# A change to a kernel

A Trainium2 kernel in raw Bass. Each change is traced through the code before it is run; then its result is given, and at the end why.

## The inputs

From the reference program:

~~~python
D_MODEL = 1024
BATCH = 1
SEQ = 256
DEPTH = 4
GRID_W = 64
CTX_LEN = 256
N_MIXERS = 3
Q_BLOCK = 128
ROPE_THETA = 10000.0
EPS = 1e-6
NEG_INF = -1e30
CONV_WIDTH = 3
N_MOD = 6
A_HEADS = 8
A_KV_HEADS = 2
A_HEAD_DIM = D_MODEL // A_HEADS
FILTER_BANDS = 16
FILTER_EMB_DIM = 1 + 2 * FILTER_BANDS
FILTER_WIDTH = 64
FILTER_SIN_FREQ = 1.0
DECAY_TARGET = 1e-2
DECAY_FAST_PCT = 0.3
DECAY_SLOW_PCT = 1.5
C_HEADS = 16
C_KV_HEADS = 2
C_HEAD_DIM = D_MODEL // C_HEADS
WINDOW = 128
D_FF = 2816
N_A = (DEPTH + 2) // 3
N_B = (DEPTH + 1) // 3
N_C = DEPTH // 3
kernel_name = "hybrid_interleaved_dit_ctx_prefix"
_drawn_inputs = setup_inputs
def setup_inputs(seed: int = 0) -> dict:
    key = jax.random.key(seed)
    ks = iter(jax.random.split(key, 40))
    def nrm(shape, scale=1.0):
        return jax.random.normal(next(ks), shape, jnp.float32) * scale
    d = D_MODEL
    a_cols = (A_HEADS + 2 * A_KV_HEADS) * A_HEAD_DIM
    c_cols = (C_HEADS + 2 * C_KV_HEADS) * C_HEAD_DIM
    return {
        'x': nrm((BATCH, SEQ, d)),
        'c': nrm((BATCH, d)),
        'ctx': nrm((BATCH, CTX_LEN, d)),
        'c_ctx': nrm((d,)),
        'mod_w': nrm((DEPTH, d, N_MOD * d), d ** -0.5),
        'mod_b': nrm((DEPTH, N_MOD * d), 0.02),
        'norm_g': 1.0 + nrm((DEPTH, 4, d), 0.05),
        'ffn_w_up': nrm((DEPTH, d, 2 * D_FF), d ** -0.5),
        'ffn_conv_w': nrm((DEPTH, CONV_WIDTH, D_FF), CONV_WIDTH ** -0.5),
        'ffn_conv_b': nrm((DEPTH, D_FF), 0.02),
        'ffn_w_down': nrm((DEPTH, D_FF, d), D_FF ** -0.5),
        'a_w_qkv': nrm((N_A, d, a_cols), d ** -0.5),
        'a_q_gain': 1.0 + nrm((N_A, A_HEAD_DIM), 0.05),
        'a_k_gain': 1.0 + nrm((N_A, A_HEAD_DIM), 0.05),
        'a_w_out': nrm((N_A, A_HEADS * A_HEAD_DIM, d), (A_HEADS * A_HEAD_DIM) ** -0.5),
        'b_w_in': nrm((N_B, d, 3 * d), d ** -0.5),
        'b_b_in': nrm((N_B, 3 * d), 0.02),
        'b_conv_w': nrm((N_B, CONV_WIDTH, 3 * d), CONV_WIDTH ** -0.5),
        'b_conv_b': nrm((N_B, 3 * d), 0.02),
        'b_f_w1': nrm((N_B, FILTER_EMB_DIM, FILTER_WIDTH), FILTER_EMB_DIM ** -0.5),
        'b_f_b1': nrm((N_B, FILTER_WIDTH), 0.1),
        'b_f_w2': nrm((N_B, FILTER_WIDTH, FILTER_WIDTH), FILTER_WIDTH ** -0.5),
        'b_f_b2': nrm((N_B, FILTER_WIDTH), 0.1),
        'b_f_w3': nrm((N_B, FILTER_WIDTH, FILTER_WIDTH), FILTER_WIDTH ** -0.5),
        'b_f_b3': nrm((N_B, FILTER_WIDTH), 0.1),
        'b_f_w4': nrm((N_B, FILTER_WIDTH, 2 * d), FILTER_WIDTH ** -0.5),
        'b_skip': nrm((N_B, d)),
        'b_w_out': nrm((N_B, d, d), d ** -0.5),
        'b_b_out': nrm((N_B, d), 0.02),
        'c_w_qkv': nrm((N_C, d, c_cols), d ** -0.5),
        'c_b_qkv': nrm((N_C, c_cols), 0.02),
        'c_sink': nrm((N_C, C_HEADS)),
        'c_w_out': nrm((N_C, C_HEADS * C_HEAD_DIM, d), (C_HEADS * C_HEAD_DIM) ** -0.5),
        'c_b_out': nrm((N_C, d), 0.02),
    }
def setup_inputs(seed=0):
    import zlib
    import numpy as np
    out = dict(_drawn_inputs(seed))
    spreads = {}
    factors = {'ffn_conv_b': 4.547,
     'a_q_gain': 4.871,
     'a_k_gain': 4.345,
     'b_b_in': 3.776,
     'b_conv_b': 4.085,
     'b_b_out': 23.629,
     'c_b_qkv': 4.864,
     'c_sink': 8.0,
     'c_b_out': 4.963}
    for name, (base, spread) in spreads.items():
        noise = np.random.default_rng([zlib.crc32(name.encode()), seed]).standard_normal(out[name].shape)
        drawn = base * np.exp(spread * noise) if base else spread * noise
        out[name] = jnp.asarray(drawn.astype(out[name].dtype))
    for name, factor in factors.items():
        out[name] = (out[name] * factor).astype(out[name].dtype)
    return out
~~~

## The kernel

This version passes the check below. Parts that the changes do not touch are left out, as marked.

~~~python
import math
from contextlib import ExitStack
import numpy as np
import concourse.bass as bass
from concourse import mybir
F32 = mybir.dt.float32
F32R = mybir.dt.float32r
ALU = mybir.AluOpType
ACT = mybir.ActivationFunctionType
AX = mybir.AxisListType
P = 128
D = 1024
KT = D // P
SEQ = 256
CTX = 256
TOK = SEQ + CTX
DEPTH = 4
# ... lines 18 to 21 left out
TW = 256
A_HEADS, A_KV, A_DH = 8, 2, 128
C_HEADS, C_KV, C_DH = 16, 2, 64
FEMB, FW = 33, 64
NMOD = 6
# ... lines 27 to 39 left out
TILES = []
# ... lines 41 to 135 left out
def build(nc, a, out):
    es = ExitStack()
    with es:
        def sem(name):
            return es.enter_context(nc.semaphore(name))
# ... lines 141 to 144 left out
        def place(name, shape, dt=F32, at=None):
            n = -(-4 * math.prod(shape[1:]) // 32) * 32
            off = cur[0] if at is None else at
            if at is None:
                cur[0] += n
                assert cur[0] <= base + 4 * slab_words, (name, cur[0] - base, 4 * slab_words)
            return nc.alloc_sbuf_tensor_at(name, shape, dt, offset=off)
        H = place("h", [P, KT, TOK])
        U_AT = cur[0]
        UH = place("u_hi", [P, KT, TOK], F32R)
        UL = place("u_lo", [P, KT, TOK], F32R)
        M0 = cur[0]
        MH = place("mid_hi", [P, FM, TOK], F32R)
        ML = place("mid_lo", [P, FM, TOK], F32R)
        M_END = cur[0]
        W_AT = cur[0]
        RAW = place("w_raw", [P, 3, KT * TW])
        WL = place("w_lo", [P, 3, KT * TW], F32R, at=W_AT)
        WH = place("w_hi", [P, 3, KT * TW], F32R)
        SQ_AT = cur[0]
        SQ = place("squares", [P, 2, TOK])
        CV = place("conv", [P, 2, TOK])
        MR = place("mod_raw", [P, 2, 4, TW])
        MA_AT = cur[0]
        MA = place("mod_acc", [P, 2, 2, TW])
        par = place("par", [P, NPAR * P])
        ident_t = place("ident", [P, P + 3])
        ones = place("ones", [P, P])
        S2 = place("silu_c", [P, KT, 32])
        SQA = place("square_sum", [P, TOK])
        modv = place("modv", [P, 2, NMOD * KT])
        coef = place("coef", [P, 2, 4, KT])
        small = place("small", [P, 6, 5, 2])
# ... lines 178 to 188 stand in the diff
                at = M0 + off if off is not None else at
                n = 4 * math.prod(shape[1:])
                assert at + n <= M_END, name
                got.append(place(name, shape, at=at))
                at += n
            return got
        OM, TC = region(("o_mixer", [P, KT, TOK], 0), ("normed", [P, KT, TOK], None))
# ... lines 196 to 206 left out
        YS, VX, IF = region(("y_spec", [P, 2, 4, 512], 4 * (16 * TOK + 5 * D + 12 * P)),
                            ("x1v_tok", [P, 2, 2, 512], None), ("idft", [P, 4, SEQ], None))
        MG = [place(f"mod_unit{s}", [P, KT, TW], at=U_AT + 8 * D * s) for s in range(4)]
        MG += region(*((f"mod_unit{s}", [P, KT, TW], 8 * D * (s - 4)) for s in range(4, 8)))
        MG += region(*((f"mod_unit{s}", [P, KT, TW], 4 * (20 * TOK + ROPE_COLS) + 8 * D * (s - 8)) for s in range(8, 11)))
        FA = place("f_act", [P, 2, SEQ], at=SQ_AT)
        FT = place("f_arg", [P, 2, SEQ], at=SQ_AT + 8 * SEQ)
        VC = place("v_conv", [P, 2, TOK], at=MA_AT)
# ... lines 215 to 220 left out
        modp = es.enter_context(nc.psum_tensor("modp", [P, 512], F32))
        hi2 = es.enter_context(nc.psum_tensor("hi2", [P, 2, 512], F32))
        bank = [lo4[:, 0, :], lo4[:, 1, :], lo4[:, 2, :], lo4[:, 3, :], stat[:, :], modp[:, :], hi2[:, 0, :], hi2[:, 1, :]]
        raw_in = [sem("raw_in0"), sem("raw_in1"), sem("raw_in2")]
        hi_ready, lo_ready, tile_done = sem("hi_ready"), sem("lo_ready"), sem("tile_done")
        mod_in = [sem("mod_in0"), sem("mod_in1")]
        mod_step, mod_reduced, mod_final = sem("mod_step"), sem("mod_reduced"), sem("mod_final")
        rows_in, rows_clear, const_in, x_in, tab_in = (sem("rows_in"), sem("rows_clear"), sem("const_in"),
                                                       sem("x_in"), sem("tab_in"))
        start_in = sem("start_in")
        consts_set, par_turned, par_ready, silu_ready = (sem("consts_set"), sem("par_turned"), sem("par_ready"),
                                                         sem("silu_ready"))
# ... lines 233 to 239 stand in the diff
        o_ready = sem("o_ready")
        tap0, tap1, conv_done, silu_done = sem("tap0"), sem("tap1"), sem("conv_done"), sem("silu_done")
        mf_ready, mh_ready, ml_ready = sem("mf_ready"), sem("mh_ready"), sem("ml_ready")
        out_turned, out_copied, out_stored = sem("out_turned"), sem("out_copied"), sem("out_stored")
        q_evac, q_sq, q_turned, q_root, q_cos, q_roped = (sem("q_evac"), sem("q_sq"), sem("q_turned"), sem("q_root"),
                                                          sem("q_cos"), sem("q_roped"))
        v_turned, v_ready = sem("v_turned"), sem("v_ready")
        s_ready, s_max, s_exp, s_norm, sink_set = (sem("s_ready"), sem("s_max"), sem("s_exp"), sem("s_norm"),
                                                   sem("sink_set"))
        p_turned, p_evac, pv_done, ao_hi, ao_lo = (sem("p_turned"), sem("p_evac"), sem("pv_done"), sem("ao_hi"),
                                                   sem("ao_lo"))
        z_evac, z_tap, z_conv = sem("z_evac"), sem("z_tap"), sem("z_conv")
        f_mm, f_arg, f_sin, f_h, f_spec, f_sev = (sem("f_mm"), sem("f_arg"), sem("f_sin"), sem("f_h"), sem("f_spec"),
                                                  sem("f_sev"))
        c_turned, c_vt_act, c_vt_dve, c_fwd, c_prod, c_y = (sem("c_turned"), sem("c_vt_act"), sem("c_vt_dve"),
                                                            sem("c_fwd"), sem("c_prod"), sem("c_y"))
        c_inv, c_skip, c_gated, c_hi, c_lo = sem("c_inv"), sem("c_skip"), sem("c_gated"), sem("c_hi"), sem("c_lo")
        dve_chain = sem("dve_chain")
        NL = [TOK if i < DEPTH - 1 else SEQ for i in range(DEPTH)]
        def col(name, r, n=1):
            return par[:, ROW0[name] + r:ROW0[name] + r + n]
        ATT = [i for i in range(DEPTH) if KIND[i] != 1]
        EV = {i: 12 if KIND[i] == 0 else 10 for i in ATT}
        HEADS = {i: A_HEADS if KIND[i] == 0 else C_HEADS for i in ATT}
        KINDS = {i: 3 if NL[i] == TOK else 2 for i in ATT}
# ... lines 265 to 300 left out
        def q_square(j):
            return (SQ, KD)[j % 4 // 2][:, j % 2, :]
# ... lines 303 to 306 left out
        def roped(i, h):
            q, k = (h, 8 + 4 * h // A_HEADS // 2) if KIND[i] == 0 else (h // 2, 8 + 2 * h // C_HEADS)
            return turns_ahead(i) + max(TURNS[i].index(q), TURNS[i].index(k)) + 1
        OV = [NL[k // 2] // SEQ for k in range(2 * DEPTH)]
        UV = [2 if k % 2 == 0 else OV[k] for k in range(2 * DEPTH)]
        U0 = [KT * sum(UV[:k]) for k in range(2 * DEPTH)]
# ... lines 313 to 318 stand in the diff
            SQH[k] = len(USED)
            for v in range(UV[k]):
# ... lines 321 to 332 stand in the diff
            return (r, 16) if r < 8 else (8 + (r - 8) % 3, 16 * ((r - 8) // 3 + 1))
        UNITS = {t: list(range(4 * t, 4 * t + 4)) for t in range(2, 6)}
        UNIT_LOADS = {0: [11, 12, 13], 1: [14, 15, 16], 2: [17, 18, 19], 3: [20, 21, 22], 4: [23]}
        MODS = {}
        k = MOD0
        for i in range(DEPTH - 1):
# ... lines 339 to 360 left out
        def _(sp):
# ... lines 362 to 365 left out
            def raw(n):
                if n >= NT:
                    return
                name, j, r0, nr, c0, w = TILES[n]
# ... lines 370 to 414 left out
        def _(pe):
            mm = nc.tensor.matmul
            def reduce_mod(k):
# ... lines 418 to 423 left out
                for v in range(2):
                    for cc in range(2):
                        at = v * NMOD * KT + (r // 2) * 2 + cc
                        last = mm(modp[:, at:at + 1], MA[:, k // 2 % 2, v, cc * P:(cc + 1) * P], ones[:, 0:1],
                                  start=True, stop=True)
                last.then_inc(mod_reduced, 1)
            turning = []
            def unit_rows(r):
# ... lines 432 to 435 left out
                for k in range(KT):
                    j = 32 * (k % 4)
                    last = mm(modp[j:j + 32, TW:2 * TW], S2[:, k, :], MG[s][:, k, :], start=(k < 4), stop=(k >= 4))
                last.then_inc(group_done, 1)
                turning.append(r)
            def unit_cols():
# ... lines 442 to 445 left out
                for cc in range(2):
                    c = 2 * r + cc
                    last = mm(modp[:, c:c + NMOD * KT + 1:NMOD * KT], MROW[:, r % 2, cc * P:(cc + 1) * P], pick,
                              start=True, stop=True)
                last.then_inc(group_cols, 1)
            def tile(n, q, N, hi, lo, first, last, kt0=0, arrive=None, s0=0, done=True, after=None):
# ... lines 452 to 458 left out
                for k in range(nr):
                    if arrive:
                        arrive(kt0 + k)
                    for m in range(w // P):
                        o = bank[b0 + m][:, s0:N]
                        c = slice(m * P, (m + 1) * P)
                        x, y = hi[:, kt0 + k, s0:N], lo[:, kt0 + k, s0:N]
                        mm(o, h3[:, k, c], x, start=(first and k == 0), stop=False)
                        mm(o, h3[:, k, c], y, start=False, stop=False)
                        ins = mm(o, l3[:, k, c], x, start=False, stop=(last and k == nr - 1))
                    if after:
                        after(k)
# ... lines 471 to 476 left out
                if done:
                    ins.then_inc(tile_done, 1)
                    for x in END.get(n, []):
                        reduce_mod(x)
            def first_tiles(n, q, sub, widths):
# ... lines 482 to 506 stand in the diff
                last = nc.tensor.transpose(bank[6 + t // 4][:, (t % 4) * P:(t % 4 + 1) * P], PR[:, t, :], ident)
            last.then_inc(par_turned, 1)
            pe.wait_ge(x_in, 64)
            for c in range(KT):
                if c >= 4:
                    pe.wait_ge(h_loaded, c - 3)
                for t in range(4):
                    last = nc.tensor.transpose(bank[c % 4][:, t * P:(t + 1) * P], XR[:, t, c * P:(c + 1) * P], ident)
                last.then_inc(x_turned, 1)
            pe.wait_ge(consts_set, 1)
            pe.wait_ge(par_ready, 2)
            u_norm(0)
            pe.wait_ge(silu_ready, 1)
# ... lines 520 to 525 stand in the diff
                if j >= 2:
                    pe.wait_ge(q_roped, g - 1)
                if j == 0 and i > 0:
                    pe.wait_ge(mod_final, i + 2)
                if j == 0:
                    pe.wait_ge(*((tab_in, TAB_AT[i]) if i else (start_in, 32)))
                pe.wait_ge(q_evac, evacuated(i, r))
                if KIND[i] == 0:
                    if r == 9 or r == 0 and i == 0:
                        pe.wait_ge(q_root, norms_ahead(i) + (1 if r == 9 else 2))
                    if r < 8:
                        for b in range(NL[i] // P):
                            mm(bank[4][:, 4 * r + b:4 * r + b + 1], q_square(j)[:, b * P:(b + 1) * P], ones[:, 0:1],
                               start=True, stop=True)
                    else:
                        mm(bank[QSUM(i)], ones[:, :], q_square(j), start=True, stop=True)
# ... lines 542 to 545 left out
                else:
                    mm(bank[4 + r % 2], rope_mat(1 + 2 * (r - 8)), QK[:, 8, :], start=True, stop=True)
                    src, mat = QK[:, 8, 0:SEQ], rope_mat(2 + 2 * (r - 8))
                mm(bank[6 + j % 2][:, 0:SEQ], mat, src, start=True, stop=True).then_inc(q_turned, 1)
            def turn_v(i, j):
                pe.wait_ge(q_evac, ahead(EV, i) + EV[i])
                src = QK[:, EV[i] - VCH[i] + j, :]
                for t in range(4):
                    last = nc.tensor.transpose(o_bank(i, j)[:, t * P:(t + 1) * P], src[:, t * P:(t + 1) * P], ident)
                last.then_inc(v_turned, 1)
            def scores(i, xs):
# ... lines 557 to 569 left out
                for b in range(subs):
                    for x in xs:
# ... lines 572 to 577 left out
                        if t < 2:
                            ins = mm(s_bank(x), q[:, t * P:(t + 1) * P], k, start=True, stop=True)
                        else:
                            ins = mm(s_bank(x)[:, b * CTX:(b + 1) * CTX], q[:, SEQ + b * P:SEQ + (b + 1) * P],
                                     k[:, SEQ:TOK], start=True, stop=True)
                        if b == subs - 1:
                            ins.then_inc(s_ready, 1)
            def attention(i, issued):
                G, A = ahead(NH, i), KIND[i] == 0
                KN, W = KINDS[i], STEP[i]
                part = HEADS[i] // 2
                def turn(x):
# ... lines 590 to 596 left out
                    for kt in range(4 if t < 2 else 2):
                        for b in range(1 if t < 2 else 2):
                            at = kt * (1 if t < 2 else 2) + b
                            src = kt * P if t < 2 else (CTX if A else CTX + 4) * b + kt * P
                            last = nc.tensor.transpose(t_bank(i, x)[:, at * P:(at + 1) * P], p[:, src:src + P], ident)
                    last.then_inc(p_turned, 1)
                def pv(g, piece):
# ... lines 604 to 612 left out
                    for u in range(2):
                        kt = 2 + u if piece == 2 else 2 * piece + u
                        for h in heads:
# ... lines 616 to 618 left out
                            if A:
                                last = mm(o_bank(i, g)[:, s], VT[:, kt, kv * P:(kv + 1) * P], src,
                                          start=(kt == 0 or piece == 2 and u == 0), stop=(kt == 3))
                            else:
                                e = C_DH * (h % 2)
                                last = mm(o_bank(i, g)[e:e + C_DH, s], VT[:, kt, kv * C_DH:(kv + 1) * C_DH], src,
# ... lines 625 to 638 left out
            def filter_stage(t):
# ... lines 640 to 659 left out
                else:
                    pe.wait_ge(f_h, 4)
                    for x in range(2 * (t - 7), 2 * (t - 7) + 2):
# ... lines 663 to 667 left out
                        for kt in range(2):
                            last = mm(bank[6 + x % 2], DF[:, kt, blk * P:(blk + 1) * P], src[:, kt, hf * 512:(hf + 1) * 512],
                                      start=(kt == 0), stop=(kt == 1))
                        last.then_inc(f_spec, 1)
            def long_conv():
                def turn(w):
# ... lines 674 to 680 left out
                    for tt in range(2):
                        for c in range(4):
                            last = nc.tensor.transpose(bank[4 + tt][:, c * P:(c + 1) * P],
                                                       XV[:, 4 * hf + c, st * SEQ + tt * P:st * SEQ + (tt + 1) * P], ident)
                    last.then_inc(c_turned, 1)
                def forward(w):
# ... lines 687 to 692 left out
                    for j in range(4):
                        for tt in range(2):
                            last = mm(bank[j], DF[:, tt, j * P:(j + 1) * P], VX[:, w % 2, tt, :],
                                      start=(tt == 0), stop=(tt == 1))
                    last.then_inc(c_fwd, 1)
                def inverse(w):
# ... lines 699 to 704 left out
                    for c in range(4):
                        for j in range(4):
                            last = mm(bank[6 + c // 2][:, (c % 2) * SEQ:(c % 2 + 1) * SEQ], YS[:, w % 2, j, c * P:(c + 1) * P],
                                      IF[:, j, :], start=(j == 0), stop=(j == 3))
                    last.then_inc(c_inv, 1)
# ... lines 710 to 718 left out
            for i in range(DEPTH):
                N = NL[i]
# ... lines 721 to 732 left out
                else:
                    first_tiles(n0, q0, 2 * i, (N, TOK))
                    issued = 0 if KIND[i] == 2 else 3 if i == 0 else 4
                    def after(k, i=i, t=0, issued=issued):
# ... lines 737 to 741 left out
                    for t in range(2, 6):
                        tile(n0 + t, q0 + t, TOK if t == 5 else N, UH, UL, True, True,
                             after=lambda k, t=t, after=after: after(k, t=t))
# ... lines 745 to 753 left out
                for t in range(4):
                    tile(n0 + t, q0 + t, N, UH, UL, True, True, arrive=arrive if t == 0 else None)
# ... lines 756 to 758 left out
                first_tiles(n0, q0, 2 * i + 1, (N, N))
                for t in range(2, FM):
                    tile(n0 + t, q0 + t, N, UH, UL, True, True)
                n0, q0 = FIRST["down", i], PAIR0["down", i]
                for t in range(12):
                    pair, third = divmod(t, 3)
                    tile(n0 + t, q0 + pair, N, MH, ML, third == 0, third == 2, kt0=8 * third,
                         arrive=(lambda k, b=i * FM: pe.wait_ge(ml_ready, b + k + 1)) if pair == 0 else None)
                o_norm(2 * i + 1)
            for x in range(4):
# ... lines 769 to 775 stand in the diff
        def _(act):
            f = nc.scalar.activation
            def hi(n):
                if n >= NT:
                    return
                words = TILES[n][3] * TILES[n][5]
                act.wait_ge(raw_in[n % 3], 16 * (n // 3 + 1))
                f(WH[:, n % 3, 0:words], RAW[:, n % 3, 0:words], ACT.Copy).then_inc(hi_ready, 1)
            def square(s, src, N, **kw):
                if s >= 2:
                    act.wait_ge(*USED[s - 2])
                f(SQ[:, s % 2, 0:N], src, ACT.Square, **kw).then_inc(sq_ready, 1)
            def root(s, src, dst):
                act.wait_ge(stat_step, s)
# ... lines 790 to 796 stand in the diff
                    for c in range(KT):
# ... lines 798 to 806 stand in the diff
                    act.wait_ge(group_cols, r - 1)
                f(MROW[:, r % 2, :], modp[:, TW:2 * TW], ACT.Copy).then_inc(group_rows, 1)
            def pre_norm(k):
                if k > 0:
                    norm_sums(k)
                shift = 3 * KT * (k % 2)
                for v in range(UV[k]):
                    s = slice(v * SEQ, (v + 1) * SEQ)
                    for c in range(KT):
                        act.wait_ge(un_ready, U0[k] + KT * v + c + 1)
                        b = modv[:, v, shift + c:shift + c + 1]
                        f(UH[:, c, s], TC[:, c, s], ACT.Identity, bias=b).then_inc(uh_ready, 1)
            def o_chunks(k, t, q, dst, N, bias):
# ... lines 820 to 822 left out
                for m in range(2):
                    square(SQO[k] + 2 * t + m, bank[2 * (q % 2) + m][:, 0:N], N, **arg(m))
                if t == 3:
                    o_root(k)
                for m in range(2):
                    f(dst[:, 2 * t + m, 0:N], bank[2 * (q % 2) + m][:, 0:N], fn, **arg(m)).then_inc(o_ready, 1)
# ... lines 829 to 835 left out
            for c in range(KT):
                act.wait_ge(x_turned, c + 1)
                f(H[:, c, :], bank[c % 4], ACT.Copy).then_inc(h_loaded, 1)
# ... lines 839 to 843 left out
            def exps(i, x):
                G, A = ahead(NH, i), KIND[i] == 0
# ... lines 846 to 853 left out
                if t < 2:
# ... lines 855 to 858 left out
                    last = f(dst, src, ACT.Exp, scale=sc, bias=sl[:, 1, 0:1], accum_out=sl[:, 2, 0:1])
                else:
                    for b in range(2):
# ... lines 862 to 867 left out
                        last = f(dst, src, ACT.Exp, scale=sc, bias=sl[:, 1, b:b + 1], accum_out=sl[:, 2, b:b + 1])
                last.then_inc(s_exp, 1)
            def attention_in(i):
                n0, q0, A = FIRST["in", i], PAIR0["in", i], KIND[i] == 0
                def q_norm(r):
                    act.wait_ge(q_turned, turns_ahead(i) + TURNS[i].index(r) + 1)
                    if r == 7:
                        nb = NL[i] // P
# ... lines 876 to 881 left out
                def evac(t):
                    b0 = 2 * ((q0 + t) % 2)
                    for m, c in enumerate(CH[i][t]):
                        if A and c < 10:
                            N = NL[i] if c < 8 else TOK
# ... lines 887 to 915 left out
            def attention(i):
                G, GG = ahead(NH, i), ahead(GROUPS, i)
                KN, W = KINDS[i], STEP[i]
# ... lines 919 to 992 left out
            for i in range(DEPTH):
                N = NL[i]
# ... lines 995 to 1008 left out
                for s in range(FM // 2):
# ... lines 1010 to 1024 left out
                    for m in range(2):
                        c = 2 * s + m
                        act.wait_ge(mf_ready, i * FM + c + 1)
                        f(MH[:, c, 0:N], CV[:, m, 0:N], ACT.Copy).then_inc(mh_ready, 1)
# ... lines 1029 to 1040 left out
        def _(dve):
            tt, ts, stt = nc.vector.tensor_tensor, nc.vector.tensor_scalar, nc.vector.scalar_tensor_tensor
            chained = [0]
            def link(ins):
                chained[0] += 1
                ins.then_inc(dve_chain, 1)
                dve.wait_ge(dve_chain, chained[0])
# ... lines 1048 to 1054 left out
            def mod(k):
# ... lines 1056 to 1058 left out
                for j in range(4):
                    for v in range(2):
                        s = S2[:, 4 * (k % 2) + j, v:v + 1]
                        acc = MA[:, k // 2 % 2, v, :]
                        if j == 0 and k % 2 == 0:
                            ts(acc, MR[:, k % 2, j, :], s, None, ALU.mult).then_inc(mod_step, 1)
                        else:
                            dve.wait_ge(mod_step, 8 * (k - MOD0) + 2 * j + v - 1)
                            stt(acc, MR[:, k % 2, j, :], s, acc, ALU.mult, ALU.add).then_inc(mod_step, 1)
            def finish_mod(i, part):
                W = NMOD * KT
                c0, c1 = (0, W) if i else ((0, 2 * KT), (2 * KT, W))[part]
# ... lines 1071 to 1074 left out
                for v in range(2):
                    ins = tt(modv[:, v, c0:c1], modp[:, v * W + c0:v * W + c1], col("mod_b", i * W + c0, c1 - c0), ALU.add)
                link(ins)
                for v in range(2):
                    g = [col("norm_g", (4 * i + n) * KT, KT) for n in range(4)]
                    m = [modv[:, v, j * KT:(j + 1) * KT] for j in range(NMOD)]
                    if c0 == 0:
                        ins = stt(coef[:, v, 0, :], m[1], 1.0, g[0], ALU.add, ALU.mult)
                    if c1 == W:
                        tt(coef[:, v, 1, :], m[2], g[1], ALU.mult)
                        stt(coef[:, v, 2, :], m[4], 1.0, g[2], ALU.add, ALU.mult)
# ... lines 1086 to 1137 stand in the diff
            dve.wait_ge(par_turned, 1)
            nc.vector.tensor_copy(par[:, 0:512], bank[6])
            nc.vector.tensor_copy(par[:, 512:NPAR * P], bank[7][:, 0:NPAR * P - 512]).then_inc(par_ready, 2)
            dve.wait_ge(silu_ready, 1)
            dve.wait_ge(par_ready, 2)
            dve.wait_ge(h_loaded, KT)
            def rope(i, j):
# ... lines 1145 to 1147 left out
                if KIND[i] == 0 and r >= 8:
                    dve.wait_ge(q_root, norms_ahead(i) + r - 7)
                    link(nc.vector.reciprocal(CV[:, r % 2, :], CV[:, r % 2, :]))
                    tt(QK[:, r, SEQ:TOK], QK[:, r, SEQ:TOK], CV[:, r % 2, SEQ:TOK], ALU.mult)
                dve.wait_ge(q_turned, g + 1)
                link(tt(tmp, turned[:, 0:SEQ], sinT, ALU.mult))
                if KIND[i] == 0 and r >= 8:
                    dve.wait_ge(q_cos, QCOS(i, j) + 1)
                    link(tt(tmp, tmp, QK[:, r, 0:SEQ], ALU.add))
                    tt(QK[:, r, 0:SEQ], tmp, CV[:, r % 2, 0:SEQ], ALU.mult).then_inc(q_roped, 1)
                elif r < 8:
                    dve.wait_ge(q_cos, QCOS(i, j) + 1)
                    tt(QK[:, r, 0:SEQ], tmp, QK[:, r, 0:SEQ], ALU.add).then_inc(q_roped, 1)
                else:
                    nc.vector.tensor_copy(KD[:, r - 8, SEQ:TOK], bank[4 + r % 2][:, SEQ:TOK])
                    link(tt(KD[:, r - 8, 0:SEQ], bank[4 + r % 2][:, 0:SEQ], cosT, ALU.mult))
                    tt(KD[:, r - 8, 0:SEQ], KD[:, r - 8, 0:SEQ], tmp, ALU.add).then_inc(q_roped, 1)
# ... lines 1165 to 1172 left out
            def attention(i):
                G, GG, A = ahead(NH, i), ahead(GROUPS, i), KIND[i] == 0
                KN, W = KINDS[i], STEP[i]
                scale = (A_DH if A else C_DH) ** -0.5
                def peak(x):
# ... lines 1178 to 1180 left out
                    nb = 1 if t < 2 else 2
# ... lines 1182 to 1186 left out
                    for b in range(nb):
                        ins = nc.vector.tensor_tensor_reduce(PB[:, x % 6, b * (CTX + 4):b * (CTX + 4) + w],
# ... lines 1189 to 1191 left out
                def negate(x):
                    h, t = HALVES[i][x]
                    sl = small[:, x % 6, :, :]
                    nb = 1 if t < 2 else 2
                    if A:
                        ins = tt(sl[:, 1, 0:nb], sl[:, 0, 0:nb], q_scale[:, 1, 4 * h + t:4 * h + t + nb], ALU.mult)
                    else:
                        ins = ts(sl[:, 1, 0:nb], sl[:, 0, 0:nb], sinkb[:, h:h + 1], -1.0, ALU.max, ALU.mult)
                    ins.then_inc(s_max, 1)
                def normalise(x):
                    h, t = HALVES[i][x]
                    nb = 1 if t < 2 else 2
# ... lines 1204 to 1206 left out
                    for b in range(nb):
                        c0 = b * (CTX if A else CTX + 4)
                        s = slice(c0, c0 + TOK // nb)
                        ins = ts(p[:, s], p[:, s], sl[:, 3, b:b + 1], None, ALU.mult)
# ... lines 1211 to 1217 left out
                def o_lo(g):
                    N = NL[i]
# ... lines 1220 to 1332 left out
            for i in range(DEPTH):
                N = NL[i]
# ... lines 1335 to 1349 left out
                V = N // SEQ
                def halves(x):
                    return x[:, 0:N].rearrange("p (v t) -> p v t", v=V)
                for s in range(FM // 2):
# ... lines 1354 to 1356 left out
                    for m in range(2):
                        c = 2 * s + m
                        dve.wait_ge(tap0, i * FM + c + 1)
                        stt(conv[m][:, :, 1:SEQ], gate[m][:, :, 0:SEQ - 1], col("ffn_conv_w", 3 * i * FM + c),
                            conv[m][:, :, 1:SEQ], ALU.mult, ALU.add).then_inc(tap1, 1)
                    for m in range(2):
                        c = 2 * s + m
                        dve.wait_ge(tap1, i * FM + c + 1)
                        stt(conv[m][:, :, 0:SEQ - 1], gate[m][:, :, 1:SEQ], col("ffn_conv_w", (3 * i + 2) * FM + c),
                            conv[m][:, :, 0:SEQ - 1], ALU.mult, ALU.add).then_inc(conv_done, 1)
# ... lines 1367 to 1369 left out
                    for m in range(2):
# ... lines 1371 to 1373 left out
                        tt(CV[:, m, 0:N], CV[:, m, 0:N], bank[2 * ((q0 + 2 * s + 1) % 2) + m][:, 0:N],
                           ALU.mult).then_inc(mf_ready, 1)
# ... lines 1376 to 1382 left out
                residual(2 * i + 1, OF)
                if i + 1 < DEPTH:
# ... lines 1385 to 1391 left out
        def _(pool):
            tt = nc.gpsimd.tensor_tensor
            nc.gpsimd.memset(PR[:, :, :], 0.0).then_inc(rows_clear, 1)
            def o_squares(k):
                N = NL[k // 2]
                pool.wait_ge(sq_ready, SQO[k] + 2)
                if k > 0:
                    pool.wait_ge(stat_step, SUMMED["o", k - 1] - 2)
                tt(SQA[:, 0:N], SQ[:, 0, 0:N], SQ[:, 1, 0:N], ALU.add).then_inc(sq_added, 1)
                for c in range(2, KT - 2):
# ... lines 1402 to 1407 stand in the diff
                    if KIND[i] == 0 or r < 8:
                        pool.wait_ge(q_turned, turns_ahead(i) + j + 1)
                        tt(QK[:, r, 0:SEQ], QK[:, r, 0:SEQ], cosT, ALU.mult).then_inc(q_cos, 1)
            def sinks(i):
                G = ahead(NH, i)
                for x, (h, t) in enumerate(HALVES[i]):
# ... lines 1414 to 1419 left out
            def long_conv():
                pool.wait_ge(f_h, 4)
                pool.dma_start(IF[:, :, :], a["k_idft"].rearrange("(j p) t -> p j t", p=P)).then_inc(tab_in, 16)
                def y(w):
                    tmp = [SQ[:, 0, :], SQ[:, 1, :], CV[:, 0, :], CV[:, 1, :]]
                    for b in range(2):
# ... lines 1426 to 1430 left out
                        tt(y, y, tmp[2 * b + 1], ALU.add).then_inc(c_y, 1)
                def gate(w):
                    hf, st = divmod(w, 2)
                    s = slice(st * SEQ, (st + 1) * SEQ)
                    for c in range(4):
                        pool.wait_ge(c_skip, 4 * w + c + 1)
                        tt(XV[:, 4 * hf + c, s], XV[:, 4 * hf + c, s], X0[:, 4 * hf + c, s], ALU.mult).then_inc(c_gated, 1)
# ... lines 1438 to 1465 left out
            for i in range(DEPTH):
                N = NL[i]
                if i > 0:
                    load_tables(i)
                if KIND[i] == 1:
                    load_filter()
                    long_conv()
                else:
                    attention_in(i)
# ... lines 1475 to 1484 stand in the diff
        src = a[name]
        flat = src.rearrange({1: "(r q) -> r q", 2: "a (r q) -> (a r) q",
                              3: "a b (r q) -> (a b r) q"}[len(src.shape)], q=P)
        r = 0
        while r < k:
# ... lines 1490 to 1520 left out
~~~

## The check

Each version is built for the chip and then run in the instruction-level simulator with its race detector on. The run must end, and the outputs must be finite and agree with the reference within bounds. A version can fail by a data race, a semaphore race, a deadlock, NaN or inf, wrong values, a read of memory that it has not written, or a refusal by the build. The simulator fills memory that was never written with NaN and refuses most reads of bytes that still belong to an earlier tile.

## Change 1, to the kernel above

~~~diff
--- before.py
+++ after.py
@@ -178,11 +178,12 @@
         q_scale = place("q_scale", [P, 2, 4 * A_HEADS])
         sinkb = place("sink", [P, C_HEADS])
         eps = place("eps", [P, 1])
+        inv_rms = place("inv_rms", [P, 8])
         ident = ident_t[:, 0:P]
         not_first = ident_t[:, P:P + 1]
         pick = ident_t[:, P + 1:P + 3]
         OF = place("o_mlp", [P, KT, TOK], at=U_AT)
-        RMS_O, RMS_H = CV[:, 0, :], CV[:, 1, :]
+        DIAG_O, DIAG_H = CV[:, 0, :], CV[:, 1, :]
         def region(*items):
             got, at = [], M0
             for name, shape, off in items:
@@ -233,7 +234,8 @@
         x_turned, h_loaded = sem("x_turned"), sem("h_loaded")
         sq_ready, sq_added, stat_step, root_ready = (sem("sq_ready"), sem("sq_added"), sem("stat_step"),
                                                      sem("root_ready"))
-        gated, h_added = sem("gated"), sem("h_added")
+        gated, h_even, h_odd = sem("gated"), sem("h_even"), sem("h_odd")
+        diag_ready, inv_spread = sem("diag_ready"), sem("inv_spread")
         un_ready, uh_ready, u_ready = sem("un_ready"), sem("uh_ready"), sem("u_ready")
         group_in = [sem(f"group_in{g}") for g in range(len(MG))]
         group_done, group_rows, group_cols = sem("group_done"), sem("group_rows"), sem("group_cols")
@@ -313,6 +315,7 @@
         R0 = [KT * sum(OV[:k]) for k in range(2 * DEPTH)]
         SQO, SQH, ROOT = {}, {}, {}
         SUMMED = {}
+        SPREAD = {}
         USED = []
         nr = na = nm = 0
         for k in range(2 * DEPTH):
@@ -321,12 +324,23 @@
                 USED += [(stat_step, nm + c + 1) for c in range(KT)]
                 nm += KT
                 SUMMED["h", k, v] = nm
+                SPREAD["h", k, v] = len(SPREAD)
                 ROOT["h", k, v], nr = nr, nr + 1
             SQO[k] = len(USED)
             USED += [(sq_added, na + max(1, c)) for c in range(KT - 2)] + [(stat_step, nm + 2), (stat_step, nm + 3)]
             na, nm = na + KT - 3, nm + 3
             SUMMED["o", k] = nm
+            for v in range(OV[k]):
+                SPREAD["o", k, v] = len(SPREAD)
             ROOT["o", k], nr = nr, nr + 1
+        def h_part(k, v, c):
+            return h_odd if c % 2 else h_even, (R0[k] + KT * v) // 2 + c // 2 + 1
+        def stat_cols(what, v):
+            return 2 * v if what == "o" else 4 + 2 * v
+        def spread_bank(what, v):
+            return bank[6 + v if what == "o" else 7 - v][:, 0:SEQ]
+        def diag(what, v):
+            return (DIAG_O if what == "o" else DIAG_H)[:, v * SEQ:(v + 1) * SEQ]
         def u_part(k, v, c):
             return u_ready, U0[k] + KT * v + c + 1
         def unit_slot(r):
@@ -482,25 +496,39 @@
                 V = UV[sub]
                 for v in range(V):
                     ts = [t for t in range(2) if v * SEQ < widths[t]]
+                    if v == 0 and sub > 0:
+                        spread("h", sub, 0)
                     for t in ts:
+                            mid = v == 0 and V > 1 and sub > 0 and t == ts[-1]
                             tile(n + t, q + t, (v + 1) * SEQ, UH, UL, True, True, s0=v * SEQ,
+                                 after=(lambda k: spread("h", sub, 1) if k == 2 else None) if mid else None,
                                  arrive=(lambda k, v=v: pe.wait_ge(*u_part(sub, v, k))) if t == ts[0] else None,
                                  done=(v + 1) * SEQ >= widths[t])
-            def sum_squares(s, out, first, last):
-                pe.wait_ge(sq_ready, s + 1)
-                mm(out, ones[:, :], SQ[:, s % 2, 0:out.shape[1]], start=first, stop=last).then_inc(stat_step, 1)
+            def sum_columns(src, at, nb, first, last):
+                for b in range(nb):
+                    ins = mm(bank[4][:, at + b:at + b + 1], src[:, b * P:(b + 1) * P], ones[:, 0:1],
+                             start=(first and b == 0), stop=(last and b == nb - 1))
+                ins.then_inc(stat_step, 1)
+            def spread(what, k, v):
+                pe.wait_ge(diag_ready, SPREAD[what, k, v] + 1)
+                mm(spread_bank(what, v), ones[:, :], diag(what, v), start=True, stop=True).then_inc(inv_spread, 1)
             def o_norm(k):
-                if k > 0:
-                    pe.wait_ge(root_ready, ROOT["o", k])
-                out = bank[4][:, 0:NL[k // 2]]
+                nb = NL[k // 2] // P
                 pe.wait_ge(sq_added, (k + 1) * (KT - 3))
-                mm(out, ones[:, :], SQA[:, 0:NL[k // 2]], start=True, stop=False).then_inc(stat_step, 1)
+                pe.wait_ge(root_ready, ROOT["o", k])
+                sum_columns(SQA, 0, nb, True, False)
                 for c in (KT - 2, KT - 1):
-                    sum_squares(SQO[k] + c, out, False, c == KT - 1)
+                    pe.wait_ge(sq_ready, SQO[k] + c + 1)
+                    sum_columns(SQ[:, c % 2, :], 0, nb, False, c == KT - 1)
+                for v in range(OV[k]):
+                    spread("o", k, v)
             def u_norm(k):
                 for v in range(UV[k]):
+                    pe.wait_ge(root_ready, ROOT["h", k, v])
                     for c in range(KT):
-                        sum_squares(SQH[k] + KT * v + c, bank[6 + v][:, 0:SEQ], c == 0, c == KT - 1)
+                        s = SQH[k] + KT * v + c
+                        pe.wait_ge(sq_ready, s + 1)
+                        sum_columns(SQ[:, s % 2, :], stat_cols("h", v), 2, c == 0, c == KT - 1)
             pe.wait_ge(const_in, 16)
             pe.wait_ge(rows_in, 16 * N_ROW_DMAS)
             for t in range(NPAR):
@@ -520,6 +548,8 @@
             for r in range(8):
                 unit_rows(r)
                 unit_cols()
+            for v in range(2):
+                spread("h", 0, v)
             def turn_q(i, j):
                 r = TURNS[i][j]
                 g = turns_ahead(i) + j
@@ -769,7 +799,7 @@
                 t, g = divmod(x, 2)
                 for c in range(4):
                     if t == 0:
-                        pe.wait_ge(h_added, R0[-1] + 4 * g + c + 1)
+                        pe.wait_ge(*h_part(2 * DEPTH - 1, 0, 4 * g + c))
                     last = nc.tensor.transpose(bank[x][:, c * P:(c + 1) * P], H[:, 4 * g + c, t * P:(t + 1) * P], ident)
                 last.then_inc(out_turned, 1)
         @block.scalar
@@ -790,7 +820,7 @@
                 f(dst, src, ACT.Sqrt, scale=1.0 / D, bias=eps[:, :]).then_inc(root_ready, 1)
             def o_root(k):
                 N = NL[k // 2]
-                root(SUMMED["o", k], bank[4][:, 0:N], RMS_O[:, 0:N])
+                root(SUMMED["o", k], bank[4][:, 0:N // P], inv_rms[:, 0:N // P])
             def norm_sums(k):
                 for v in range(UV[k]):
                     s = slice(v * SEQ, (v + 1) * SEQ)
@@ -798,9 +828,10 @@
                         if k == 0:
                             act.wait_ge(h_loaded, c + 1)
                         elif v < OV[k - 1]:
-                            act.wait_ge(h_added, R0[k - 1] + KT * v + c + 1)
+                            act.wait_ge(*h_part(k - 1, v, c))
                         square(SQH[k] + KT * v + c, H[:, c, s], SEQ)
-                    root(SUMMED["h", k, v], bank[6 + v][:, 0:SEQ], RMS_H[:, s])
+                    at = stat_cols("h", v)
+                    root(SUMMED["h", k, v], bank[4][:, at:at + 2], inv_rms[:, at:at + 2])
             def unit_row(r):
                 act.wait_ge(group_done, r + 1)
                 if r >= 2:
@@ -1086,52 +1117,60 @@
                         ins = tt(coef[:, v, 3, :], m[5], g[3], ALU.mult)
                 ins.then_inc(mod_final, 1)
                 dve.wait_ge(mod_final, i + 2 if i else part + 1)
+            def invert(what, k, vs):
+                dve.wait_ge(root_ready, ROOT["o", k] + 1 if what == "o" else ROOT["h", k, vs[-1]] + 1)
+                c0, c1 = stat_cols(what, vs[0]), stat_cols(what, vs[-1]) + 2
+                link(nc.vector.reciprocal(inv_rms[:, c0:c1], inv_rms[:, c0:c1]))
+                for v in vs:
+                    for b in range(2):
+                        at = stat_cols(what, v) + b
+                        ins = ts(diag(what, v)[:, b * P:(b + 1) * P], ident, inv_rms[:, at:at + 1], None, ALU.mult)
+                    ins.then_inc(diag_ready, 1)
             def residual(k, O):
-                dve.wait_ge(root_ready, ROOT["o", k] + 1)
+                invert("o", k, list(range(OV[k])))
                 for v in range(OV[k]):
                     s = slice(v * SEQ, (v + 1) * SEQ)
-                    link(nc.vector.reciprocal(RMS_O[:, s], RMS_O[:, s]))
-                    def scaled(c):
-                        stt(TC[:, c, s], O[:, c, s], coef[:, v, 1 + 2 * (k % 2), c:c + 1], RMS_O[:, s], ALU.mult,
-                            ALU.mult).then_inc(gated, 1)
+                    dve.wait_ge(inv_spread, SPREAD["o", k, v] + 1)
                     def add(c):
                         dve.wait_ge(gated, R0[k] + KT * v + c + 1)
-                        tt(H[:, c, s], H[:, c, s], TC[:, c, s], ALU.add).then_inc(h_added, 1)
+                        tt(H[:, c, s], H[:, c, s], TC[:, c, s], ALU.add).then_inc(h_odd, 1)
                     for c in range(KT):
                         dve.wait_ge(o_ready, k * KT + c + 1)
-                        scaled(c)
-                        if c > 0:
+                        stt(TC[:, c, s], O[:, c, s], coef[:, v, 1 + 2 * (k % 2), c:c + 1], spread_bank("o", v), ALU.mult,
+                            ALU.mult).then_inc(gated, 1)
+                        if c % 2 == 0 and c > 0:
                             add(c - 1)
                     add(KT - 1)
             def pre_norm(k):
                 shift = 3 * KT * (k % 2)
                 if k > 0:
-                    dve.wait_ge(h_added, R0[k - 1] + KT * OV[k - 1])
+                    dve.wait_ge(h_even, (R0[k - 1] + KT * OV[k - 1]) // 2)
+                    dve.wait_ge(h_odd, (R0[k - 1] + KT * OV[k - 1]) // 2)
+                    invert("h", k, [0])
                 else:
-                    for v in range(2):
-                        dve.wait_ge(root_ready, ROOT["h", k, v] + 1)
-                        link(nc.vector.reciprocal(RMS_H[:, v * SEQ:(v + 1) * SEQ], RMS_H[:, v * SEQ:(v + 1) * SEQ]))
+                    invert("h", 0, [0])
+                    invert("h", 0, [1])
                     lo(0)
                     lo(1)
                     finish_mod(0, 0)
                 for v in range(UV[k]):
                     s = slice(v * SEQ, (v + 1) * SEQ)
                     def scaled(c):
-                        stt(TC[:, c, s], H[:, c, s], coef[:, v, 2 * (k % 2), c:c + 1], RMS_H[:, s], ALU.mult,
+                        stt(TC[:, c, s], H[:, c, s], coef[:, v, 2 * (k % 2), c:c + 1], spread_bank("h", v), ALU.mult,
                             ALU.mult).then_inc(un_ready, 1)
                     def low(c):
                         dve.wait_ge(uh_ready, U0[k] + KT * v + c + 1)
                         stt(UL[:, c, s], TC[:, c, s], modv[:, v, shift + c:shift + c + 1], UH[:, c, s].bitcast(F32),
                             ALU.add, ALU.subtract).then_inc(u_ready, 1)
-                    if k > 0:
-                        dve.wait_ge(root_ready, ROOT["h", k, v] + 1)
-                        link(nc.vector.reciprocal(RMS_H[:, s], RMS_H[:, s]))
+                    dve.wait_ge(inv_spread, SPREAD["h", k, v] + 1)
                     scaled(0)
                     scaled(1)
                     for c in range(KT):
                         if c + 2 < KT:
                             scaled(c + 2)
                         low(c)
+                        if c == 5 and v == 0 and UV[k] > 1 and k > 0:
+                            invert("h", k, [1])
             nc.vector.memset(S2[:, :, :], 0.0)
             nc.vector.memset(eps[:, :], EPS)
             nc.vector.memset(ones[:, :], 1.0).then_inc(consts_set, 1)
@@ -1402,6 +1441,12 @@
                     pool.wait_ge(sq_ready, SQO[k] + c + 1)
                     pool.wait_ge(sq_added, k * (KT - 3) + c - 1)
                     tt(SQA[:, 0:N], SQA[:, 0:N], SQ[:, c % 2, 0:N], ALU.add).then_inc(sq_added, 1)
+            def residual(k):
+                for v in range(OV[k]):
+                    s = slice(v * SEQ, (v + 1) * SEQ)
+                    for c in range(0, KT, 2):
+                        pool.wait_ge(gated, R0[k] + KT * v + c + 1)
+                        tt(H[:, c, s], H[:, c, s], TC[:, c, s], ALU.add).then_inc(h_even, 1)
             def attention_in(i):
                 pool.wait_ge(*((tab_in, TAB_AT[i]) if i else (start_in, 32)))
                 for j, r in enumerate(TURNS[i]):
@@ -1475,10 +1520,12 @@
                     if KIND[i] == 2:
                         sinks(i)
                 o_squares(2 * i)
+                residual(2 * i)
                 for c in range(FM):
                     pool.wait_ge(mh_ready, i * FM + c + 1)
                     tt(ML[:, c, 0:N], CV[:, c % 2, 0:N], MH[:, c, 0:N].bitcast(F32), ALU.subtract).then_inc(ml_ready, 1)
                 o_squares(2 * i + 1)
+                residual(2 * i + 1)
 def row_loads(a, rows):
     loads = []
     for name, k in ROWS:
~~~

### Trace

1. The diff in order.
- Hunk 1: new SBUF `inv_rms` [P, 8]. `DIAG_O`/`DIAG_H` replace the RMS names on `CV`.
- Hunk 2: `h_added` splits into `h_even`/`h_odd`; `diag_ready` and `inv_spread` are added.
- Hunk 3: `SPREAD` table, `h_part`, `stat_cols`, `spread_bank` (banks 6, 7) and `diag`.
- Hunk 4: PE sums squares into bank 4 columns 0-7 and spreads the inverses through banks 6 and 7. `first_tiles` gains spreads.
- Hunks 5-6: spreads for sub 0; output transposes wait on `h_part`.
- Hunks 7-8: ACT roots go from [P, 512] to a few columns.
- Hunk 9: DVE `invert`, residual, pre_norm.
- Hunks 10-11: Pool adds the even chunks of H.

2. Arithmetic. `sum_columns` uses src[:, 128 tokens] as stationary and a ones column as moving, so out[token, 0] is the sum over partitions. Root and reciprocal give 1/rms with the token on the partition. `ts(diag..., ident, inv_rms[:, at:at+1])` gives a diagonal, and ones.T @ diag puts inv[n] on every row. The two 128-column blocks cover SEQ = 256. The old values are reproduced.

3. Do the written bits survive? For o with nb = 4, the SQA call starts only at b = 0, which clears the bits of the whole bank. Columns 1-3 then find clear bits and overwrite, as the Trainium skill's PSUM page states. The calls for c = 6 and 7 use no start and accumulate. For h, v = 0, columns 4-5 behave the same. At v = 1 the start clears the bits of columns 4-5, but that group has ended and its data stays.

4. Bank 4, PE against ACT. Can PE write v = 1 while ACT reads v = 0? `pe.wait_ge(root_ready, ROOT["h", k, v])`: in sub 0, ROOT is 0, 1 and then 2 for o. PE therefore waits for 1 before v = 1 and for 2 before o. In sub 1, v = 0 waits for 3, which includes the o root. Each earlier root has finished reading. Query sums also use bank 4 columns 0-31, but they follow `q_evac`. That evacuation follows tiles that need `u_ready`, so both h roots are complete.

5. Counts. `stat_step` rises once per `sum_columns`: 8 per h part and 3 per o, matching `nm`. Pool's `SUMMED["o", k - 1] - 2` is still the step of the SQA sum. The SPREAD order is h0v0=0, h0v1=1, o0v0=2, o0v1=3, h1v0=4, h1v1=5. DVE inverts in that order: [0], [1], [0,1], [0], then [1] after low(5). PE spreads in that order too. At the tail, sub 6 has h v0, h v1, o v0 and sub 7 has h v0, o v0; both loops use UV and OV.

6. Even and odd chunks. DVE adds 1 at c=2, 3 at c=4, 5 at c=6, then 7. Pool adds 0, 2, 4, 6. Each engine gives 4 increments per (k, v). `h_part(0,1,0)` is h_even >= 8//2+0+1 = 5, the first even add of v = 1. For the output, R0[7] = 8*13 = 104, so the bases are 52 and c=7 waits for h_odd 56. Each semaphore has one incrementing engine.

7. Does Pool read TC before it is written, or does DVE overwrite it first? Pool waits `gated >= R0 + KT*v + c + 1`, the exact stt. The next writer of TC is pre_norm, behind waits on both full counts; v = 1 uses other columns. H even chunks are read by ACT squares and DVE stt only after these waits or `h_part`. The next H write follows `gated` of a later sub-layer, after all those reads. Pool works lane for lane, so no cross-core partition is read.

8. Banks 6 and 7. For o, PE writes bank 6, increments, then writes bank 7 while DVE reads bank 6: different banks. h v0 goes to bank 7 after DVE has passed every residual stt. h v1 goes to bank 6 while DVE may still read bank 7. After `first_tiles`, every u part has arrived, so DVE has finished both banks before `turn_q` writes bank 6 + j%2. Sub 0 reuses the par banks; diag_ready comes after the par copies on DVE.

9. `diag` lives in CV. Before DIAG_O is written at odd k, Pool's ML subtraction reads CV; that leads to ml_ready, down tiles, sums, root_ready and then DVE, so it is ordered. DIAG_H v1 is written in its own columns. PE reads it at k == 2 of the second tile, before that tile's completion, and CV's next writers follow tile results. ident was loaded by DMA: DVE passed `h_loaded`, which follows PE transposes issued after `const_in`. The `link` after reciprocal orders the same-engine read of the scalar.

10. Deadlock across the new PE-to-DVE dependence. In sub 1, PE runs tile 0 of v=0, needing low(0..7). DVE does `invert("h", k, [1])` after low(5); it needs the v=1 root. ACT does both roots in `norm_sums` before any UH, and PE does both sums in `u_norm`. Their call placement for k > 0 is in left-out lines, but the sums must precede the first tile, since UH waits on the roots. Then PE tile 1 reaches k == 2 and spreads.

11. One more edge arises: DVE at v = 1 now needs PE inside tile 1, which needs that tile's low weights. If `lo(n0+1)` ran after pre_norm, both would stop. The later calls are left out. The printed start does `lo(0)` and `lo(1)` before the sub 0 body, and there are three weight slots, which fits two tiles ahead; this stays a residual risk. The last layer's widths (256, 512) give ts=[0,1] at v=0, mid at t=1, and ts=[1] at v=1: the spread occurs once.

12. o_norm blocks PE on diag_ready. DVE reaches `invert` after root_ready, which needs only sums already issued. Pool's `residual(2*i)` follows `o_squares(2*i)` and waits only on `gated`. Pool's ML loop comes later and needs H first anyway. No cycle appears.

13. Operand rules. Each stt has one PSUM tensor input and one SBUF input, which is allowed. Pool touches only SBUF. The DVE's ts scalar is [P, 1]. PE reads SBUF only. inv_rms adds 32 bytes. The visible placements, taking about 7 par blocks, come to about 217,900 bytes of 229,376. slab_words is left out, so no exact limit can be formed.

14. Weighing. No count, bank or buffer closes badly. The riskiest new access is DVE reading bank 6 for h v1 after PE's spread inside tile 1; it is closed by `dve.wait_ge(inv_spread, SPREAD["h", k, v] + 1)`. What remains is the unseen position of the weight splitting. The forecast is that the version passes, with deadlock as the leading alternative.

Verdict before the run: it passes the check (chance of passing: 82 in 100).

### Result

The version passed the check. It also gave the right result on a Trainium2 chip.

## Why change 1 passed

A near version failed with a data race:

~~~text
PsumBankConflict: PSUM bank conflict (core 0): DVE READ(hi2) and the earlier PE WRITE(hi2) both use PSUM bank 6, partitions 0-31, and nothing orders them: the earlier instruction is PE instruction #1139 and engine DVE is only synchronized with PE instructions through #1138.
Prior Instruction I-2269 :  PE Matmult wait:S[diag_ready]>=4 out=[dt.float32@hi2_set+256:[[1024, 128], [1, 256]]] in=[dt.float32@conv_58_set+256:[[1024, 128], [1, 256]], dt.float32@ones_63_set:[[128, 128], [1, 128]]] start_tensor_calc=True stop_tensor_calc=True tile_size=(128, 128) tile_position=(0, 0)  update:S[inv_spread]++1
[cut]
~~~

From that version to this one:

~~~diff
--- before.py
+++ after.py
@@ -339,5 +339,5 @@
             return 2 * v if what == "o" else 4 + 2 * v
         def spread_bank(what, v):
-            return bank[6][:, v * SEQ:(v + 1) * SEQ] if what == "o" else bank[7 - v][:, 0:SEQ]
+            return bank[6 + v if what == "o" else 7 - v][:, 0:SEQ]
         def diag(what, v):
             return (DIAG_O if what == "o" else DIAG_H)[:, v * SEQ:(v + 1) * SEQ]
~~~

The easiest place to break is the o norm with two halves. `o_norm` issues `spread("o", k, v)` for v = 0 and then v = 1. Each waits only on `diag_ready`, and `invert` supplies both increments before DVE enters its residual loop. DVE then waits `dve.wait_ge(inv_spread, SPREAD["o", k, v] + 1)`, so at v = 0 it is ordered only behind the first spread, and nothing holds back the second. What keeps this right is `bank[6 + v if what == "o" else 7 - v]`: the v = 0 readers use bank 6 while PE writes bank 7.

The near version put both halves in bank 6, at `v * SEQ`. Its message shows exactly this pair. The PE Matmult waits `diag_ready]>=4`, which is SPREAD["o", 0, 1] + 1 = 4, and writes `hi2_set+256`, the second half. DVE is synchronized only through #1138, one PE instruction before #1139. Disjoint columns do not help: the PSUM skill page makes the bank and quadrant the unit of collision, and the message names bank 6, partitions 0-31.

The h spreads use 7 - v. Bank 7 is rewritten for h v = 0 only after the residual reads, because its diagonal follows them in DVE's program and waits on both `h_even` and `h_odd`.

The trace in hindsight. Step 8 decided it: bank 6 and then bank 7 for o, "different banks", is the separation the near run lacked. Step 1 miscounts: "Hunk 4: PE sums squares" is the fifth of twelve hunks, and the later labels shift with it. Step 14 ranked the h v = 1 read as riskiest, but the near run broke at o v = 1. The pass settles step 11's doubt about where the weight splitting sits, and step 10's left-out call placement. It shows that the placements of step 13 fit, but it does not confirm the total there, which rested on a guessed par size.

To carry over. When a PE result is spread in parts, the reader waits for each part separately and nothing makes PE wait for that reader, check that the next part's write falls in a different PSUM bank or quadrant from the part still being read; different columns of one bank are not enough.
